# A change to a kernel

A Trainium2 kernel in Tile. Each change is traced through the code before it is run; then its result is given, and at the end why.

## The inputs

From the reference program:

~~~python
D_MODEL = 1024
BATCH = 1
SEQ = 256
DEPTH = 2
CTX_LEN = 256
GRID_W = 64
EPS = 1e-6
BR_WIDTH = D_MODEL // 2
N_BRANCH = 3
DA_SUB = 64
DA_VDIM = 2 * DA_SUB
DA_HEADS = BR_WIDTH // DA_VDIM
DA_QK = DA_HEADS * 2 * DA_SUB
BLOCK_Q = 128
ROPE_BASE = 10000.0
ROPE_NF = DA_SUB // 4
HY_WIDTH = BR_WIDTH
HY_SHORT = 3
HY_BANDS = 16
HY_EMB = 1 + 2 * HY_BANDS
HY_HIDDEN = 64
HY_TARGET = 1e-2
HY_FAST_DECAY = 0.3
HY_SLOW_DECAY = 1.5
HY_MIN_DECAY = math.log(HY_TARGET) / HY_SLOW_DECAY
HY_MAX_DECAY = math.log(HY_TARGET) / HY_FAST_DECAY
GM_WIDTH = BR_WIDTH
GM_GROUPS = 8
GM_CHUNK = 128
COL_K = 0
COL_V = COL_K + DA_QK
COL_Q = COL_V + BR_WIDTH
COL_GA = COL_Q + DA_QK
COL_HY = COL_GA + BR_WIDTH
COL_GB = COL_HY + 3 * HY_WIDTH
COL_GM = COL_GB + BR_WIDTH
COL_GC = COL_GM + 2 * GM_WIDTH
COL_MG = COL_GC + BR_WIDTH
COL_END = COL_MG + N_BRANCH * D_MODEL
N_HEADS = 16
HEAD_DIM = 64
ATTN_DIM = N_HEADS * HEAD_DIM
ROT_DIM = HEAD_DIM // 4
ROPE_THETA = 500000.0
D_FF = 2816
def setup_inputs(seed=0):
    out = dict(first_inputs(seed))
    for name, value in second_inputs(seed + 1).items():
        if name != "x":
            out[name + "_2"] = value
    return out
def setup_inputs(seed=0):
    import zlib
    import numpy as np
    out = dict(_drawn_inputs(seed))
    spreads = {}
    factors = {'da_lambda': 5.81,
     'da_subln': 4.72,
     'hy_short_b': 3.471,
     'gm_ln_g': 8.0,
     'gm_ln_b': 8.0,
     'gm_bs': 2.708,
     'ffn1_norm_2': 5.003,
     'mix_norm_2': 7.568,
     'ffn2_norm_2': 5.536,
     'kv_norm_2': 8.0,
     'final_norm_2': 2.722}
    for name, (base, spread) in spreads.items():
        noise = np.random.default_rng([zlib.crc32(name.encode()), seed]).standard_normal(out[name].shape)
        drawn = base * np.exp(spread * noise) if base else spread * noise
        out[name] = __import__('jax').numpy.asarray(drawn.astype(out[name].dtype))
    for name, factor in factors.items():
        out[name] = (out[name] * factor).astype(out[name].dtype)
    return out
~~~

## The kernel

This version passes the check below. Parts that the changes do not touch are left out, as marked.

~~~python
import math
from contextlib import ExitStack, nullcontext
import numpy as np
import concourse.bass as bass
import concourse.tile as tile
from concourse import mybir
from concourse.masks import make_identity
from concourse._compat import with_exitstack
F32 = mybir.dt.float32
F32R = mybir.dt.float32r
BF16 = mybir.dt.bfloat16
AF = mybir.ActivationFunctionType
# ... lines 13 to 17 left out
GAP = 2600.0
# ... lines 19 to 23 left out
def model(ctx: ExitStack, tc: tile.TileContext, I, COL, out, dump=None):
# ... lines 25 to 28 left out
    wp = ctx.enter_context(tc.tile_pool(name="weights", bufs=1))
    psA = ctx.enter_context(tc.tile_pool(name="psA", bufs=4, space=bass.MemoryType.PSUM))
    psB = ctx.enter_context(tc.tile_pool(name="psB", bufs=1, space=bass.MemoryType.PSUM))
    def bank(shape=(128, 512), tag="aux"):
        return psB.tile(list(shape), F32, name=tag, tag=tag, bufs=2 if tag == "aux" else 1)
    def mbank():
        return psA.tile([128, 512], F32, name="mm", tag="mm")
    bg, owed = [], [0.0]
    def step():
        try:
            owed[0] += next(bg[0])
        except StopIteration:
            bg.pop(0)
    def tick(ns):
        owed[0] = max(owed[0] - ns, 0.0) if bg else 0.0
        if bg and owed[0] == 0.0:
            step()
    def drain():
        while bg:
            step()
        owed[0] = 0.0
# ... lines 50 to 53 left out
    def col(name, l=None, n=None):
        o, w = COL[name if l is None else f"{name}{l}"]
        return cols[:, o:o + w] if n is None else cols[:, o + n:o + n + 1]
    mhalf = keep.tile([128, 8], F32, name="mhalf")
    POOL.memset(mhalf, -0.5)
    def xtile(shape=(128, 2, 1024), dt=F32):
        return keep.tile(list(shape), dt, name="xs", tag="xs")
    pool = ctx.enter_context(tc.tile_pool(name="work", bufs=1))
    def w2(shape=(128, 512)):
        return pool.tile(list(shape), F32, name="w2", tag="w2", bufs=4)
    def pm(shape=(128, 512)):
        return pool.tile(list(shape), F32, name="pm", tag="pm", bufs=3)
    def sqd(shape=(128, 256)):
        return pool.tile(list(shape), F32, name="sqd", tag="sqd", bufs=2)
    def small(w=1, tag="small"):
        return pool.tile([128, w], F32, name=tag, tag=tag, bufs=8)
    def slot(tag, shape, dt=F32):
        return pool.tile(shape, dt, name=tag, tag=tag, bufs=1)
# ... lines 72 to 78 left out
        raw = rawalloc.pop(0) if rawalloc else wp.tile([128, 4, 512], F32, name="raw", tag="raw", bufs=2)
# ... lines 80 to 82 left out
    def wload(W, k0, kbn, c0, n):
        raw = rawload(W, k0, kbn, c0, n)
        got = []
        for s in range(0, kbn, 2):
# ... lines 87 to 90 left out
                hi = wp.tile([128, 2, 512], F32R, name="hi", tag="hi", bufs=4)
# ... lines 92 to 94 left out
            got.append([(k0 + s + i, hi[:, i, :n], lo[:, i, :n]) for i in range(m)])
# ... lines 96 to 101 left out
    def lin(W, KB, c0, n, xs_, evac, tmajor=0, last=None, ready=lambda t: None):
# ... lines 103 to 109 left out
        if 2 * tmajor < KB:
            for t in range(len(xs_)):
                ready(t)
# ... lines 113 to 126 left out
        for t in range(len(xs_)):
            ready(t)
# ... lines 129 to 132 left out
    def linT(W, KB, c0, nb, movs, T, evac, mid=None):
        per = 512 // T
        ps = [mbank() for _ in range((nb + per - 1) // per)]
        for k0 in range(0, KB, 4):
# ... lines 137 to 141 left out
            for which in [[p] for p in parts] if k0 == 0 and mid else [parts]:
                if k0 == 0 and mid and which[0] is parts[1]:
# ... lines 144 to 167 left out
        raw = rawalloc.pop(0) if rawalloc else wp.tile([128, 4, 512], F32, name="raw", tag="raw", bufs=2)
# ... lines 169 to 171 left out
            hi = wp.tile([128, 2, 512], F32R, name="hi", tag="hi", bufs=4)
# ... lines 173 to 195 left out
    def rsqrt(a, b, eps, tag="rstd"):
        r = pool.tile([128, 1], F32, name=tag, tag=tag, bufs=8 if tag == "rstdb" else 6)
        if b is None:
# ... lines 199 to 201 left out
        powers.append(POOL.tensor_tensor(r, r, mhalf[:, :1], op=OP.pow))
        return r
    def norm_rstd(src, xn):
        s2 = small(2)
        for q in range(2):
            ACT.activation(xn[q], src[:, q * 512:(q + 1) * 512], AF.Square, scale=1.0 / 32, accum_out=s2[:, q:q + 1])
        return rsqrt(s2[:, 0:1], s2[:, 1:2], EPS, "rstdb")
# ... lines 209 to 211 left out
        hi, lo = halves_of(h)
# ... lines 213 to 216 left out
        hi, lo = halves_of(h)
# ... lines 218 to 225 left out
    def first():
# ... lines 227 to 244 left out
        def ada(l, js, mod, full=False):
            for j in js:
                ps = mbank() if full is False else bank()
                for k0 in (0, 4):
                    if full is not False:
                        raw = full.pop(0) if isinstance(full, list) else rawload(I["ada_w"][l], k0, 4, j * 512, 512)
                        quad = [(k0 + i, raw[:, i, :]) for i in range(4)]
                    else:
                        quad = []
                        for i, tag in enumerate(("hi", "lo")):
                            raw = wp.tile([128, 2, 512], F32, name=tag, tag=tag, bufs=4)
                            kk = k0 + 2 * i
                            SP.dma_start(raw, I["ada_w"][l][kk * 128:(kk + 2) * 128, j * 512:(j + 1) * 512]
                                         .rearrange("(k p) n -> p k n", p=128))
                            quad += [(kk, raw[:, 0, :]), (kk + 1, raw[:, 1, :])]
                    for i, (kb, w) in enumerate(quad):
                        last_ada[0] = PE.matmul(ps[32 * i:32 * i + 32, :], lhsT=cfull[:, kb, :], rhs=w,
                                            start=k0 == 0, stop=k0 == 4)
                with tc.high_priority():
                    half = [sqd(), sqd()]
                    for i, r in enumerate(half):
                        (ACT.copy if i else DVE.tensor_copy)(r, ps[:, i * 256:(i + 1) * 256])
                    for b in range(4):
                        c = slice(b * 128, (b + 1) * 128)
                        PE.transpose(ps[:, c], half[b // 2][:, (b % 2) * 128:(b % 2 + 1) * 128], ident)
                    pc = small(8, "sum").rearrange("p (b u) -> p b u", u=2)
                    DVE.tensor_reduce(pc, ps.rearrange("p (b g r) -> p b r g", g=4, r=32)[:, :, 0:3:2, :],
                                      axis=AX.X, op=OP.add)
                    d = mod[:, j // 2, (j % 2) * 4:(j % 2) * 4 + 4, :]
                    bias = col("ada_b", l)[:, j * 4:j * 4 + 4].unsqueeze(2).to_broadcast([128, 4, 2])
                    DVE.tensor_tensor(d, pc, bias, op=OP.add)
                    if j >= 2:
                        g = col("norm_pre", l)[:, (j % 2) * 4:(j % 2) * 4 + 4]
                        DVE.scalar_tensor_tensor(d, d, 1.0, g.unsqueeze(2).to_broadcast([128, 4, 2]),
                                                 op0=OP.add, op1=OP.mult)
        def cond_rows():
            cf = crow.rearrange("p u k -> p (u k)")
            for i in range(4):
                c = cf[:, i * 512:(i + 1) * 512]
                t = w2()
                ACT.activation(t, c, AF.Tanh, scale=0.5)
                DVE.scalar_tensor_tensor(c, t, 1.0, c, op0=OP.add, op1=OP.mult)
        def cond_cols(jobs, place):
            blocks = [(job, b) for job in jobs for b in range(4)]
            loaded = []
            for i in range(len(blocks) + 2):
                if i < len(blocks):
                    (l, n, nu, d), b = blocks[i]
                    wt = place()
                    SP.dma_start(wt, I["ada_t"][l][(n + b) * 128:(n + b + 1) * 128, :])
                    loaded.append(wt)
                if i >= 2:
                    (l, n, nu, d), b = blocks[i - 2]
                    wt = loaded.pop(0)
                    for u in range(nu):
                        junk = pool.tile([128, 1024], BF16, name="w2", tag="w2", bufs=4)
                        DVE.tensor_tensor_reduce(junk, wt, crow[:, u, :], scale=0.5, scalar=0.0, op0=OP.mult, op1=OP.add,
                                                 accum_out=d[:, b, u:u + 1])
                    if b == 3:
                        bias = col("ada_b", l)[:, n:n + 4].unsqueeze(2).to_broadcast([128, 4, nu])
                        DVE.tensor_tensor(d[:, :, :nu], d[:, :, :nu], bias, op=OP.add)
                        if 8 <= n < 16:
                            g = col("norm_pre", l)[:, n - 8:n - 4]
                            DVE.scalar_tensor_tensor(d, d, 1.0, g.unsqueeze(2).to_broadcast([128, 4, 2]), op0=OP.add, op1=OP.mult)
                    yield 2200.0 * nu
                else:
                    yield GAP
        def gate_cols(mod):
            return mod[:, 2].rearrange("p (j b) u -> p j b u", j=2)
        def ada_gate(l, cols_, gt):
            npb = []
            for j in range(2):
                npb.append(w2())
                SP.dma_start(npb[j], I["norm_post"][l:l + 1, j * 512:(j + 1) * 512].partition_broadcast(128))
            yield 2 * GAP
            for j in range(2):
                for u in range(gt.shape[1]):
                    ps = transpose4([cols_[:, j, b, u:u + 1].to_broadcast([128, 128]) for b in range(4)])
                    DVE.tensor_tensor(gt[:, u, j * 512:(j + 1) * 512], ps.rearrange("p a b -> p (a b)"), npb[j], op=OP.mult)
                    yield GAP
        def reduced_sin(a, n, ps, b, f):
            DVE.tensor_scalar(a, ps, b, f, op0=OP.add, op1=OP.mult)
            M = 12582912.0
            DVE.tensor_scalar(n, a, 0.15915494309189535, M, op0=OP.mult, op1=OP.add)
            DVE.tensor_scalar(n, n, -M, None, op0=OP.add)
            for c_ in (6.28125, 0.0019350051879882812, 3.019916050561733e-07):
# ... lines 331 to 341 stand in the diff
            SP.dma_start(w2_, I["hy_f_w2"][l])
            w3 = st([128, 2, 512], F32)
            SP.dma_start(w3[:64], I["hy_f_w3"][l].rearrange("k (c n) -> k c n", c=2))
            room = st([128, 2, 512], F32)
# ... lines 346 to 352 stand in the diff
                with after():
# ... lines 354 to 360 stand in the diff
            for tb in range(2):
                h = [(wk[:, 0, :], room[:, 1, :])[tb], wk[:, 1, :]]
                for c in range(2):
                    ps = bank()
# ... lines 365 to 371 stand in the diff
                    DVE.tensor_tensor(f, h[0], h[1], op=op)
                    split(D[0][:, tb, :], D[1][:, tb, :], f)
# ... lines 374 to 380 stand in the diff
                    for b in range(4):
                        PE.matmul(pk[:, b, :], lhsT=h2[:, b * 128:(b + 1) * 128], rhs=ones[:, 0:2],
                                  start=tb == 0 and b == 0, stop=tb == 1 and b == 3, skip_group_check=True)
            rk = pool.tile([128, 4], F32, name="rk", tag="rk")
# ... lines 385 to 396 stand in the diff
                D = A if i < 2 else B
                ps = bank()
                c = slice(i * 128, (i + 1) * 128)
                with after():
# ... lines 401 to 407 stand in the diff
                    PE.matmul(ps[0:1, :], lhsT=Fh[:, tb, 256:257], rhs=A[hl][:, tb, :],
                              start=tb == 0 and hl == 0, stop=tb == 1 and hl == 1)
            DVE.tensor_copy(K256, Ksp[:, 0, :])
            DVE.tensor_copy(K256[0:1, :], ps[0:1, :])
            DVE.memset(Ksp[0:1, 2, :], 0.0)
            D, G = st([128, 2, 512]), st([128, 2, 4, 128])
# ... lines 414 to 420 stand in the diff
            for q in range(2):
                DVE.tensor_scalar(xn[q], src[:, q * 512:(q + 1) * 512], r, None, op0=OP.mult)
                yield q, transpose4([xn[q][:, i * 128:(i + 1) * 128] for i in range(4)], ("tr", "po")[q])
        def modulate(xh, mod, u, h, k0):
            for k in range(k0, k0 + 4, 2):
                f = w2((128, 2, 256))
                for i in range(2):
                    if i:
                        ACT.activation(f[:, i, :], xh[:, k + i, :], AF.Identity, scale=mod[:, 1, k + i, u:u + 1],
                                       bias=mod[:, 0, k + i, u:u + 1])
                    else:
                        DVE.tensor_scalar(f[:, i, :], xh[:, k + i, :], mod[:, 1, k + i, u:u + 1],
                                          mod[:, 0, k + i, u:u + 1], op0=OP.mult, op1=OP.add)
                split(h[:, 0, k:k + 2, :], h[:, 1, k:k + 2, :], f)
        rests = []
        def make_h(src, j, mod, u, h):
            xn = [pm(), pm()]
            r = norm_rstd(src, xn)
            for q in range(2):
                DVE.tensor_scalar(xn[q], src[:, q * 512:(q + 1) * 512], r, None, op0=OP.mult)
            def rest():
                yield (5000, 1000, 6000, 4000)[2 * u + j]
                for q in range(2):
                    with tc.high_priority():
                        with tc.issue_after(last_mm[0].ins):
                            ps = transpose4([xn[q][:, i * 128:(i + 1) * 128] for i in range(4)], ("tr", "po")[q])
                        f = w2((128, 4, 128))
                        for i in range(4):
                            kb = 4 * q + i
                            if i % 2:
                                ACT.activation(f[:, i, :], ps[:, i, :], AF.Identity, scale=mod[:, 1, kb, u:u + 1],
                                               bias=mod[:, 0, kb, u:u + 1])
                            else:
                                DVE.tensor_scalar(f[:, i, :], ps[:, i, :], mod[:, 1, kb, u:u + 1],
                                                  mod[:, 0, kb, u:u + 1], op0=OP.mult, op1=OP.add)
                        split(*unit_dst(h, j, q), f)
                    if q: yield 0
            rests.append(rest())
            bg.append(rests[-1])
        def made(n):
            while any(r in bg for r in rests[:n]):
                step()
        def silu2(ps):
            t = w2()
            if len(ps.shape) == 3:
                t = t[:, :ps.shape[1] * ps.shape[2]].rearrange("p (b t) -> p b t", t=ps.shape[2])
            ACT.activation(t, ps, AF.Tanh, scale=0.5)
            DVE.scalar_tensor_tensor(t, t, 1.0, ps, op0=OP.add, op1=OP.mult)
            return t
        spec = []
        def layer(l, hs, last, hooks, mid=None, beside=None):
            W = I["w_in"][l]
            nu = 1 if last else 2
            T = 256 * nu
            movs = [(0, 256, unit_T(hs[0]))] if last else [(0, 512, lambda kb: (H[:, :, 0, kb, :], H[:, :, 1, kb, :]))]
            toks = [unit_tok(h, t) for h in hs[:nu] for t in range(2)]
            alltoks = [unit_tok(h, t) for h in hs for t in range(2)]
            def zT(c0, evac, mid=None):
                linT(W, 8, c0, 4, movs, T, evac, mid)
            if last:
                ux = slot("s0", [128, 2, 4, T])
                u_, x0 = ux[:, 0], ux[:, 1]
            else:
                u_ = slot("s0", [128, 4, T])
            def conv(blk, ps, y):
                sw = [col(f"sw{l}_{j}", n=blk) for j in range(3)]
                z = w2()[:, :T]
                ACT.activation(z, ps, AF.Copy)
                ACT.activation(y, z, AF.Identity, scale=sw[1], bias=col("sb", l, blk))
                y3 = y.rearrange("p (u t) -> p u t", t=256)
                z3 = z.rearrange("p (u t) -> p u t", t=256)
                DVE.scalar_tensor_tensor(y3[:, :, 1:], z3[:, :, :255], sw[0], y3[:, :, 1:], op0=OP.mult, op1=OP.add)
                DVE.scalar_tensor_tensor(y3[:, :, :255], z3[:, :, 1:], sw[2], y3[:, :, :255], op0=OP.mult, op1=OP.add)
            def conv_to(blk, dst):
                def f(b0, m, ps):
                    for i in range(m):
                        conv(blk + b0 + i, ps[:, i, :], dst[:, b0 + i, :])
                return f
            zT(CHY + 512, conv_to(4, u_), mid)
            def v_evac(b0, m, ps):
# ... lines 501 to 505 left out
            def spectra():
# ... lines 507 to 509 left out
                for u in range(nu):
# ... lines 511 to 514 left out
                    eos.append(eo)
                yield 3 * GAP
                for u, eo in enumerate(eos):
                    for i in range(2):
# ... lines 519 to 521 left out
                        yield GAP
                    Yh = slot("s2", [128, 4, 512], F32R) if last else xtile((128, 4, 512), F32R)
                    Yl = [pool.tile([128, 2, 512], F32R, name=n, tag=n) for n in ("wh", "wl")]
                    for p in range(2):
                        U = []
                        for i in (p, 2 + p):
# ... lines 528 to 531 left out
                            U.append(ps)
# ... lines 533 to 540 left out
                        yield (3, 5)[p] * GAP
                    ends = []
                    for fs in ((0, 3), (1, 2)):
# ... lines 544 to 546 left out
                        ends.append(ps)
# ... lines 548 to 551 left out
                    yield 3 * GAP
                    for b0 in (0, 2):
# ... lines 554 to 561 left out
                        yield 2 * GAP
            conv_ = spectra()
            bg.append(conv_)
# ... lines 565 to 604 left out
            def heads():
                on.append(slot("s1", [128, 4, T]) if last else xtile((128, 4, T)))
                gap = GAP
                units = [(h, t) for h in range(4) for t in range(2 * nu)]
                stacks = {}
                def stack(h):
# ... lines 611 to 613 left out
                    for d, src, n, by in ((kst, k_, 512, 1.0), (qa, q_, T, 0.125)):
# ... lines 615 to 619 left out
                        yield gap
# ... lines 621 to 623 left out
                def scores(h, t):
# ... lines 625 to 629 left out
                    for m in range(2):
# ... lines 631 to 636 left out
                        p_.append(pe)
# ... lines 638 to 664 left out
                yield from stack(0)
                s = w = o = None
                for n in range(len(units) + 2):
                    s2 = s
                    s = None
                    if n < len(units):
                        s = scores(*units[n])
                        yield gap
                    if s2:
                        w = weights(*s2)
                        yield gap
# ... lines 676 to 678 left out
                    if w:
                        o = values(*w)
                        w = None
                        yield gap
                    if n + 1 < len(units) and units[n + 1][0] != units[n][0]:
                        yield from stack(units[n + 1][0])
            heads_ = heads()
            bg.append(heads_)
            if beside:
                bg.append(beside())
            if not last:
                x0 = slot("s1", [128, 4, T])
# ... lines 691 to 695 left out
            while conv_ in bg:
# ... lines 697 to 702 left out
            vt = slot("s2", [128, 4, 512])
# ... lines 704 to 750 left out
            def merge(i, gh, gl, first_, last_):
                gm = [(0, T, lambda kb: (gh[:, kb, :], gl[:, kb, :]))]
                for n in range(2):
                    sg = mg[:, 8:12, :] if last else slot("s1" if i else "s0", [128, 4, T])
# ... lines 755 to 757 left out
                    while later:
# ... lines 759 to 761 left out
                    def wb_evac(b0, m, ps):
# ... lines 763 to 775 left out
                        elif last_:
                            later.append(to_h)
# ... lines 778 to 780 left out
            def gpair(i):
# ... lines 782 to 786 left out
                return slot("s8", [128, 4, T], F32R), slot(("s0", "", "s7")[i], [128, 4, T], F32R)
# ... lines 788 to 791 left out
            while heads_ in bg:
# ... lines 793 to 805 left out
            drain()
            return [H[:, u] for u in range(nu)]
        def tail(l, hm, gt, res, done):
            nu = len(hm)
            toks = [unit_tok(h, t) for h in hm for t in range(2)]
            ssq = [small(2) for _ in toks]
            y = slot("s45", [128, len(toks), 1024])
            def ev(n):
                def f(t, ps):
                    u, j = divmod(t, 2)
                    c = slice(n * 512, (n + 1) * 512)
                    ACT.activation(y[:, t, c], ps, AF.Square, scale=1.0 / 32, accum_out=ssq[t][:, n:n + 1])
                    DVE.tensor_tensor(y[:, t, c], ps, gt[:, u, c], op=OP.mult)
                    if n == 1:
                        r = rsqrt(ssq[t][:, 0:1], ssq[t][:, 1:2], 16 * EPS)
                        for c in (slice(0, 512), slice(512, 1024)):
                            DVE.scalar_tensor_tensor(res[u][:, j, c], y[:, t, c], r, res[u][:, j, c], op0=OP.mult, op1=OP.add)
                        done(u, j)
                return f
            room, room2 = slot("mg", [128, 4, 2, 512], F32R), slot("s0", [128, 2, 2, 512], F32R)
            more = [(room[:, 0], room[:, 1]), (room[:, 2], room[:, 3]), (room2[:, 0], room2[:, 1]),
                    tuple(slot(t, [128, 2, 512], F32R) for t in ("wh", "wl"))]
            W = I["w_out"][l]
            if nu == 2:
                for n in range(2):
                    lin(W, 8, n * 512, 512, toks, ev(n), tmajor=4 * n, last=more if n else None)
                return
            ps = [[mbank() for _ in toks] for _ in range(2)]
            def go(t, n, halves):
                for half in halves:
                    for kb, hi, lo in half:
                        mm3(ps[n][t], *toks[t](kb), hi, lo, kb == 0, kb == 7)
                    tick(1300)
            parts = [(n, wload(W, k0, 4, n * 512, 512)) for k0, n in ((0, 0), (0, 1))]
            hlalloc.extend(more)
            parts += [(n, wload(W, k0, 4, n * 512, 512)) for k0, n in ((4, 0), (4, 1))]
            for t in range(2):
                for i, (n, halves) in enumerate(parts):
                    go(t, n, halves)
                    if i > 1:
                        with tc.high_priority():
                            ev(n)(t, ps[n][t])
        def newmod():
            return pool.tile([128, 4, 8, 2], F32, name="mod", tag="mod", bufs=2)
        cs = slot("s45", [128, 2, 1024])
        xh = [slot("s7", [128, 8, 256]), slot("s8", [128, 8, 256])]
        mod0, mod1 = newmod(), newmod()
        big = slot("mg", [128, 2, 4, 512])
        rawalloc.append(slot("s1", [128, 4, 512]))
        held = [slot("s0", [128, 4, 512]), slot("s2", [128, 4, 512]), big[:, 0], big[:, 1]]
        hs = [H[:, 0], H[:, 1]]
        def norm0(u, s):
            for j in range(2):
                for q, ps in normT(s[:, j, :]):
                    ACT.activation(xh[u][:, 4 * q:4 * q + 4, j * 128:(j + 1) * 128], ps, AF.Copy)
        ada(0, (0,), mod0)
        norm0(0, xs)
        ada(0, (2,), mod0, True)
        early.append(wload(I["w_in"][0], 0, 4, CHY + 512, 512))
        SP.dma_start(cs, cin)
        with tc.issue_after(last_split[0].ins):
            modulate(xh[0], mod0, 0, hs[0], 0)
        norm0(1, cs)
        modulate(xh[1], mod0, 1, hs[1], 0)
        bg.append(hyena_filter(0))
        def mid0():
            rawalloc.extend(held)
            raws = [rawload(I["ada_w"][0], k0, 4, j * 512, 512) for j in (1, 3) for k0 in (0, 4)]
            with tc.high_priority():
                ada(0, (1, 3), mod0, raws)
            return lambda: tc.issue_after(last_ada[0].ins)
        def mid1():
            for u in range(2):
                modulate(xh[u], mod0, u, hs[u], 4)
        mid = mid0, mid1, [(u * 256, 256, unit_T(h)) for u, h in enumerate(hs)]
        rope = pool.tile([128, 2, 2, 64], F32, name="rope", tag="rope")
        gt = []
        def beside0():
            cond_rows()
            yield GAP
            jobs = [(1, 4 * j, 2, mod1[:, j // 2, (j % 2) * 4:(j % 2) * 4 + 4, :]) for j in range(4)]
            jobs += [(0, 16 + 4 * j, 2, gcols[0][:, j]) for j in range(2)]
# ... lines 888 to 895 stand in the diff
        hm = layer(0, hs, False, hooks, mid, beside0)
        xs = xtile()
        SP.dma_start(xs, xin)
        res = [xs, slot("s7", [128, 2, 1024])]
# ... lines 900 to 906 stand in the diff
        room = slot("mg", [128, 4, 1024])
        places = iter([room[:, i % 4, :] for i in range(8)])
        gcols[0] = gate_cols(mod1)
        bg.append(cond_cols([(1, 16 + 4 * j, 1, gcols[0][:, j]) for j in range(2)], lambda: next(places)))
        def gt1():
            gt.append(slot("s2", [128, 1, 1024]))
            bg.append(ada_gate(1, gcols[0], gt[0]))
        hm = layer(1, hs, True, [lambda: None] * 4 + [gt1])
        g1 = slot("s8", [128, 1024])
        SP.dma_start(g1, I["ffn1_norm_2"][0:1].partition_broadcast(128))
        then = norm_to_h(xs, g1)
        tail(1, hm, gt[0], [xs], lambda u, j: then(j))
        dump("xs1", xs)
        return xs
    rs, pending = {}, {}
    def scaled(x, g, j, r):
        xn = [w2(), w2()]
        for q in range(2):
            c = slice(q * 512, (q + 1) * 512)
            DVE.scalar_tensor_tensor(xn[q], x[:, j, c], r, g[:, c], op0=OP.mult, op1=OP.mult)
        return xn
    def normed(x, g, j):
        with tc.high_priority():
            rs[j] = norm_rstd(x[:, j], [w2(), w2()])
            return scaled(x, g, j, rs[j])
    def turned(xn, h, j):
        for q in range(2):
            with tc.issue_after(last_mm[0].ins):
                ps = transpose4([xn[q][:, i * 128:(i + 1) * 128] for i in range(4)], ("tr", "po")[q])
            split(*unit_dst(h, j, q), ps)
    def norm_to_h(x, g):
        def f(j):
            xn = normed(x, g, j)
            def rest():
                yield (4500, 2000)[j]
                with tc.high_priority():
                    turned(xn, H[:, 0], j)
                yield 0.0
            pending[j] = rest()
            bg.append(pending[j])
        return f
    def ready(j):
        while pending.get(j) in bg:
            step()
    def second(xs):
        rot = pool.tile([128, 2, 2, 16], F32, name="rot", tag="rope")
        SP.dma_start(rot, I["rot"])
        gains = [0]
        def gain(row):
            gains[0] ^= 1
            g = slot(("s2", "s1")[gains[0]], [128, 1024])
            SP.dma_start(g, row.partition_broadcast(128))
            return g
        def ffn(Wg, Wu, Wd, beside, then):
            h = H[:, 0]
            if beside:
                bg.append(beside())
            toks = [unit_tok(h, t) for t in range(2)]
            hid = [slot(n, [128, 2, 8, 256], F32R) for n in ("mg", "s45")] + [H[:, 1]]
            sg = {}
            def g0_evac(t, ps):
                sg[t] = w2()
                ACT.activation(sg[t], ps, AF.Silu)
            def u0_evac(t, ps):
                DVE.tensor_tensor(sg[t], sg[t], ps, op=OP.mult)
                pt = transpose4([sg[t][:, i * 128:(i + 1) * 128] for i in range(4)])
                split(*unit_dst(hid[0], t, 0), pt)
            lin(Wg, 8, 0, 512, toks, g0_evac, tmajor=4, ready=ready)
            lin(Wu, 8, 0, 512, toks, u0_evac)
            for n0 in range(512, DFF, 256):
                g, u = w2((128, 2, 256)), pm((128, 2, 256))
                def g_evac(b, ps):
                    joined(g[:, b], ps)
                    if b:
                        ACT.activation(g, g, AF.Silu)
                linM(Wg, n0, h, g_evac)
                def u_evac(b, ps):
                    joined(u[:, b], ps)
                    if b:
                        DVE.tensor_tensor(u, u, g, op=OP.mult)
# ... lines 987 to 990 left out
            drain()
            then = then()
            ht = [lambda kb, t=t: unit_tok(hid[kb // 8], t)(kb % 8) for t in range(2)]
            rawalloc.append(slot("s0", [128, 4, 512]))
# ... lines 995 to 1014 left out
        def attention(hkv, hq, Wk, ck, Wv, cv, Wq, cq, mask, Wo, then):
            tq = [unit_tok(hq, t) for t in range(2)]
            tkv = tq if hkv is hq else [unit_tok(hkv, t) for t in range(2)]
# ... lines 1018 to 1021 left out
            def proj(W, c0, toks, d, scale, rotate, tmajor):
# ... lines 1023 to 1026 left out
                lin(W, 8, c0, 512, toks, f, tmajor, ready=ready if toks is tq else lambda t: None)
# ... lines 1028 to 1035 left out
            def kstacks(hf):
                for g in range(2):
# ... lines 1038 to 1040 left out
                    yield GAP2
            def heads(hf):
                for g in range(2):
# ... lines 1044 to 1047 left out
                    yield GAP2
                pT = pTs[hf] = [short[:, hf], slot(("s1", "s0")[hf], [128, 4, 4, 128])]
# ... lines 1050 to 1072 left out
                for u in [(t, g, i) for t in range(2) for g in range(2) for i in range(2)] + [None] * 2:
                    if len(begun) == 2 or not u:
                        weights(*begun.pop(0))
                    if u:
                        begun.append((*u, scores(*u)))
                    yield GAP2
            def values(hf):
                pT = pTs[hf]
                for t in range(2):
# ... lines 1082 to 1088 left out
                    yield GAP2
            pTs = {}
            short = slot("s2", [128, 2, 4, 2, 128])
            for hf in range(2):
                k[hf] = proj(Wk, ck + hf * 512, tkv, st([128, 2, 512], F32), 1.0, True, 0 if hf else 4)
                bg.append(kstacks(hf))
                q[hf] = proj(Wq, cq + hf * 512, tq, st([128, 2, 512], F32), 0.125, True, 0)
                bg.append(heads(hf))
            for hf in range(2):
                v[hf] = proj(Wv, cv + hf * 512, tkv, slot(("wh", "wl")[hf], [128, 2, 512]), 1.0, False, 0)
                bg.append(values(hf))
# ... lines 1100 to 1116 left out
            drain()
            then = then()
            for n in ("s45", None, "s7", "s8"):
                room = slot(n, [128, 2, 2, 512], F32R) if n else second_half(2, 2, 512)
                hlalloc.append((room[:, 0], room[:, 1]))
# ... lines 1122 to 1141 left out
        hkv = slot("s7", [128, 8, 256], F32R), slot("s8", [128, 8, 256], F32R)
        def shared():
            g = gain(I["kv_norm_2"].unsqueeze(0))
            for j in range(2):
                turned(scaled(xs, g, j, rs[j]), hkv, j)
                yield GAP
# ... lines 1148 to 1173 left out
    hi = _round12(x)
# ... lines 1175 to 1183 left out
    rope = np.stack([cs, sn], 1).astype(np.float32)
# ... lines 1185 to 1221 left out
def _layout(inp):
    parts, at, n = [], {}, 0
    def put(name, v):
# ... lines 1225 to 1229 left out
        parts.append(v)
        at[name] = (n, v.shape[1])
# ... lines 1232 to 1262 left out
    arrays, at = _arrays(inputs)
    I = {n: nc.dram_tensor(f"in_{n}", a.shape, F32, kind="ExternalInput").ap() for n, a in arrays.items()}
# ... lines 1265 to 1269 left out
~~~

## The check

Each version is built for the chip and then run in the instruction-level simulator with its race detector on. The run must end, and the outputs must be finite and agree with the reference within bounds. A version can fail by a data race, a semaphore race, a deadlock, NaN or inf, wrong values, a read of memory that it has not written, or a refusal by the build. The simulator fills memory that was never written with NaN and refuses most reads of bytes that still belong to an earlier tile. Tile gives a tile its slot at its first write; tiles of one tag take their slots in the order in which the code first writes them, while other ready work may be reordered; a deadlock over slots is found when the kernel is built. The race detector takes semaphore waits and drains, with what follows from them, as order. Queue order serves between TensorE's matmuls and transposes, except in the row-tile case below; on another engine it does not order a compute instruction's write after an earlier compute instruction's read, whatever the distance. It also counts as data races, when nothing orders them, two engines on one PSUM bank and 32-partition quadrant, reads included; two matmuls from different row tiles of one tiling mode into one bank and quadrant; and two Pool instructions in which different Q7 cores both read or both write the same 16 partitions, the cores being counted from each operand's start partition. A wait on an engine's compute instruction covers its earlier compute instructions. Most reads of SBUF or PSUM bytes last written under another tensor's name are refused, padding included.

## Change 1, to the kernel above

~~~diff
--- before.py
+++ after.py
@@ -331,11 +331,12 @@
                 DVE.scalar_tensor_tensor(a, n, -c_, a, op0=OP.mult, op1=OP.add)
             DVE.tensor_scalar(a, a, 3.1415925, -3.1415925, op0=OP.min, op1=OP.max)
             ACT.activation(a, a, AF.Sin)
-        def hyena_filter(l):
+        def hyena_filter(l, ready=None):
             after = nullcontext if l else lambda: tc.issue_after(last_mm[0].ins)
+            gap = (GAP, GAP / 2)[l]
             if l == 0:
-                yield 5 * GAP
-            wk = slot(("s1", "s2")[l], [128, 4, 512])
+                yield 5 * gap
+            wk = slot(("s1", "s8")[l], [128, 4, 512])
             zt, w1, w2_ = wk[:33, 2, 0:256], wk[:33, 1, 0:64], wk[:64, 1, 64:128]
             SP.dma_start(zt, I["zt"])
             SP.dma_start(w1, I["hy_f_w1"][l])
@@ -346,7 +347,7 @@
             win = [w2(), w2()]
             for tb in range(2):
                 SP.dma_start(win[tb], I["win"][:, tb, :])
-            yield 3 * GAP
+            yield 3 * gap
             hid, hid2 = wk[:64, 0, 0:256], wk[:64, 3, 0:256]
             for i, (w, x, a) in enumerate(((w1, zt, hid), (w2_, hid, hid2))):
                 ps = bank()
@@ -354,7 +355,9 @@
                     PE.matmul(ps[0:64, 0:256], lhsT=w, rhs=x, start=True, stop=True)
                 reduced_sin(a, wk[:64, 3 * i, 256:512], ps[0:64, 0:256], col(f"hy_f_b{i + 1}_", l)[0:64],
                             col(f"hy_f_freq{i}_", l)[0:64])
-                yield 3 * GAP
+                yield 3 * gap
+            while ready is not None and not ready:
+                yield GAP
             A = [pool.tile([128, 2, 512], F32R, name=n, tag=n) for n in ("wh", "wl")]
             B = [st([128, 2, 512]), st([128, 2, 512])]
             fs = [wk[:, 2, :], room[:, 0, :]]
@@ -365,7 +368,7 @@
                     with after():
                         PE.matmul(ps, lhsT=hid2[:, tb * 128:(tb + 1) * 128], rhs=w3[:64, c, :], start=True, stop=True)
                     DVE.tensor_tensor(h[c], ps, win[tb], op=OP.mult)
-                    yield GAP
+                    yield gap
                 if tb == 0:
                     DVE.memset(h[1][0:1, :], 0.0)
                 for D, op, f in ((A, OP.add, fs[0]), (B, OP.subtract, fs[1])):
@@ -374,7 +377,7 @@
                 for hc in h:
                     ACT.activation(hc, hc, AF.Square)
                 DVE.tensor_tensor(h[0], h[0], h[1], op=OP.add)
-            yield 2 * GAP
+            yield 2 * gap
             pk = bank((128, 4, 2), "po")
             with after():
                 for tb, h2 in enumerate((wk[:, 0, :], room[:, 1, :])):
@@ -385,12 +388,12 @@
             kk = small(4)
             DVE.tensor_copy(kk.unsqueeze(2), pk[:, :, 0:1])
             POOL.tensor_tensor(rk, kk, mhalf[:, :4], op=OP.pow)
-            yield 2 * GAP
+            yield 2 * gap
             Fh, Fl = st([128, 2, 512]), st([128, 2, 512])
             with after():
                 POOL.dma_start(Fh, I["Fh"])
                 POOL.dma_start(Fl, I["Fl"])
-            yield 2 * GAP
+            yield 2 * gap
             Ksp = slot(("s2", "s1")[l], [128, 4, 512])
             K256 = pool.tile([128, 512], F32, name="K256", tag="K256")
             for i in range(4):
@@ -401,7 +404,7 @@
                     for tb in range(2):
                         mm3(ps, Fh[:, tb, c], Fl[:, tb, c], D[0][:, tb, :], D[1][:, tb, :], tb == 0, tb == 1)
                 ACT.activation(Ksp[:, i, :], ps, AF.Copy)
-                yield GAP
+                yield gap
             ps = bank()
             for tb in range(2):
                 for hl in range(2):
@@ -414,7 +417,7 @@
             POOL.dma_start(D, I["D"])
             POOL.dma_start(G, I["G"])
             spec[:] = [D, G, Ksp, K256, rk]
-            yield GAP
+            yield gap
         def normT(src):
             xn = [pm(), pm()]
             r = norm_rstd(src, xn)
@@ -888,8 +891,6 @@
             yield from cond_cols(jobs, lambda: st([128, 1024], F32))
         gcols = [gate_cols(mod0)]
         def gt0():
-            drain()
-            list(hyena_filter(1))
             gt.append(slot("s2", [128, 2, 1024]))
             bg.append(ada_gate(0, gcols[0], gt[0]))
         hooks = [lambda: None] * 4 + [gt0]
@@ -900,7 +901,10 @@
         SP.dma_start(res[1], cin)
         def done0(u, j):
             make_h(res[u][:, j, :], j, mod1, u, hs[u])
+        ready = []
+        bg.append(hyena_filter(1, ready))
         tail(0, hm, gt[0], res, done0)
+        ready.append(0)
         made(2)
         dump("xs0", xs)
         gt.clear()
~~~

### Trace

1. The diff in order.
   - The `hyena_filter` head gains `ready=None` and `gap`; for l=1 the `wk` slot moves from tag "s2" to "s8" (8 KiB per partition).
   - The pacing yields become `gap`. They touch no memory.
   - A spin `while ready is not None and not ready: yield GAP` stands before `A` (tags "wh", "wl"), the `B` tiles, the "po" bank `pk`, `kk = small(4)`, and `Ksp` ("s1").
   - `gt0` loses `drain()` and `list(hyena_filter(1))`.
   - Before `tail(0)`, `ready = []` and `bg.append(hyena_filter(1, ready))` are added; after it, `ready.append(0)`.

2. Does the pacing alter anything? `gap = (GAP, GAP / 2)[l]` gives 2600.0 for l=0, the old value, and 1300.0 for l=1. Pacing only moves trace positions. Closed.

3. Is "s8" free for `wk`? Its last visible user is `gpair`, `slot("s8", [128, 4, T], F32R)`, inside layer 0, which ends with `drain()`. The tail uses "s45", "mg", "s0", "wh", "wl", while `res[1]` takes "s7" and `gt[0]` takes "s2". With T=512 the old "s8" tile is 4·512·4 = 8192 bytes, and `wk` is also 8192. No collision. The move off "s2" is needed because `gt[0]` is read there during the tail. Closed.

4. Does removing `drain()` from `gt0` let `ada_gate` read unfinished gate columns? `gcols[0]` is written by `beside0`, which layer 0 appended to `bg` before `hooks[4]` can append `ada_gate`. `step` runs only `bg[0]`, so `bg` is first in, first out, and layer 0's final `drain()` finishes both before the tail. Closed by `owed[0] += next(bg[0])`.

5. Do "wh"/"wl" clash with the tail? `more` holds tiles of those tags, created in the tail. The filter's `A` stands after the spin, which leaves only once `ready.append(0)` has run after `tail`. So A's first writes follow the tail's in code order and need nothing later to release the tail's tiles. Closed.

6. Does the spin end at trace time? `drain()` during the tail would loop for ever, but the nu=2 branch shows only `lin` calls, and lin's printed lines do not drain. After `ready.append(0)`, `made(2)` steps `bg[0]` onward. It ends as far as the printed lines show.

7. What queues behind the filter? `bg` is empty after layer 0, so the filter is `bg[0]`. In the tail, `done0` calls `make_h` four times (m1 to m4), each doing `bg.append(rests[-1])`. The filter cannot finish before `ready`, so no `rest()` runs during the tail. The trace order is therefore m1, m2, m3, m4, then the filter from `A` to `spec[:]`, then r1 and r2 under `made(2)`. Formerly the rests had no filter in front of them in `bg`.

8. Tag "pm", bufs=3. Each `make_h` does `xn = [pm(), pm()]`, first written in `norm_rstd` by the Square. Name the tiles p1,p2 (m1), p3,p4 (m2), p5,p6 (m3), p7,p8 (m4). p1, p2, p3 fill the slots.
   - p4 needs p1 released, by r1's q=0 transposes into bank "tr".
   - p5 needs p2 released, by r1's q=1 transposes into bank "po".
   
   These readers are later in the code. Does that alone deadlock? Other ready work may be reordered, so r1 may go ahead, if nothing it needs waits on p4 or p5. That has to be tested.

9. r1 q=0: the "tr" bank is not used by the filter, whose banks are `bank()` ("aux") and "po". Its `issue_after(last_mm[0].ins)` names a matmul traced before it, perhaps one of the filter's; the lines setting `last_mm` are left out. The spectrum matmuls need A, B and Fh, not `kk`. So p1 can be released and p4 written, and m2 proceeds.

10. r1 q=1: "po" has one buffer (`bufs=2 if tag == "aux" else 1`). The filter's `pk = bank((128, 4, 2), "po")` comes earlier in the code than r1's "po" tile, so r1's first write must follow pk's first write and pk's release. pk's reader is `DVE.tensor_copy(kk.unsqueeze(2), pk[:, :, 0:1])`. That instruction must run before r1 q=1.

11. When may `kk` be written? `kk = small(4)` has tag "small", bufs=8. Tiles of that tag in the tail: `ssq = [small(2) for _ in toks]` gives four, and `s2 = small(2)` in `norm_rstd` gives four, one per `make_h`. kk is the ninth, its slot released by an `ssq` tile. Is the space the question? No, the `ssq` tiles are freed after their `rsqrt`. But first writes within a tag go in code order, so kk's first write must come after the s2 of m3 and of m4.

12. m3's s2 is first written by `ACT.activation(xn[q], src[...], AF.Square, ..., accum_out=s2[:, q:q + 1])`. For q=0 the same instruction first-writes p5. By step 8, p5 needs p2 released, which needs r1 q=1. The circle is:
   - m3's Square (p5 and s2) waits for r1's q=1 transposes to release p2;
   - those wait for the "po" bank held by pk;
   - pk waits for the copy into kk;
   - kk waits, in tag order, behind m3's s2.
   
   Every link is a slot or tag order, so reordering ready work does not break it.

13. Could the old order have the same circle? There the filter ran to its end inside `gt0`, with pk and kk written before any `make_h`, and in the tail `bg` held only the rests. The new placement alone puts pk and kk between the pm writers and their readers. Could priority help? `tc.high_priority()` in `rest` does not free a bank that pk must take first.

14. Remaining: `win` holds two of four "w2" slots until the spin ends, and the filter's reads of them precede the rests' `f` tiles in code, so that link points forward. `Ksp` in "s1" is written after the tail, which uses no "s1". The definition of `st` is left out, so its rotation is not judged.

15. Weighing: no unordered access or unwritten read was found, and the slot moves for "s8", "wh" and "wl" close. The circle through "pm", "po" and "small" is certain on every schedule under in-order first writes, and would be met while the kernel is built. The forecast is a deadlock over slots; the residual doubt is in left-out lines such as the inside of `transpose4`.

Verdict before the run: it deadlocks (chance of passing: 7 in 100).

### Result

The version deadlocked.

~~~text
DeadlockException: Deadlock detected!
Tile rot_8252 (needed by I-8253, InstDMACopy from kernel.py::957) is waiting for a slot of tag 'rope' of pool 'work' (bufs=1); all of that tag's slots are held by rope_274.
Tile hi_5062 (needed by I-5064, InstActivation from kernel.py::76) is waiting for a slot of tag 'hi' (without tag= or offset=, a tile's tag is its name) of pool 'weights' (bufs=4); all of that tag's slots are held by hi_4924, hi_4928, hi_4982, hi_4986.
Tile raw_5270 (needed by I-5271, InstDMACopy from kernel.py::80) is waiting for a slot of tag 'raw' (without tag= or offset=, a tile's tag is its name) of pool 'weights' (bufs=2); all of that tag's slots are held by raw_5060, raw_5118.
Tile K256_9772 (needed by I-9773, InstDMACopy from kernel.py::1023) is waiting for a slot of tag 'K256' (without tag= or offset=, a tile's tag is its name) of pool 'work' (bufs=1); all of that tag's slots are held by K256_4825.
Tile po_4882 (needed by I-4883, InstMatmult from kernel.py::193) is waiting for a slot of tag 'po' (without tag= or offset=, a tile's tag is its name) of pool 'psB' (bufs=1); all of that tag's slots are held by po_4807.
Tile pm_4722 (needed by I-4725, InstActivation from kernel.py::207) is waiting for a slot of tag 'pm' (without tag= or offset=, a tile's tag is its name) of pool 'work' (bufs=3); all of that tag's slots are held by pm_4640, pm_4681, pm_4721.
If the tiles on a line above must be live at the same time, raise bufs= for their tag or give some of them another tag.
  line 1270, in kernel: with tile.TileContext(nc) as tc:
~~~

## Trying a fix

Steps 10 to 12 found the circle: po_4807 is `pk`, po_4882 the rest's second bank, and pm_4722 the second Square's tile in a `make_h`. `kk` waits behind a later `make_h`'s `s2`. The repair unhooks `pk`'s copy from tag "small"; `rk` can receive it.

~~~diff
--- before.py
+++ after.py
@@ -386,7 +386,6 @@
                                   start=tb == 0 and b == 0, stop=tb == 1 and b == 3, skip_group_check=True)
             rk = pool.tile([128, 4], F32, name="rk", tag="rk")
-            kk = small(4)
-            DVE.tensor_copy(kk.unsqueeze(2), pk[:, :, 0:1])
-            POOL.tensor_tensor(rk, kk, mhalf[:, :4], op=OP.pow)
+            DVE.tensor_copy(rk.unsqueeze(2), pk[:, :, 0:1])
+            POOL.tensor_tensor(rk, rk, mhalf[:, :4], op=OP.pow)
             yield 2 * gap
             Fh, Fl = st([128, 2, 512]), st([128, 2, 512])
~~~

`rk` has its own tag, last read in layer 0, so `pk` drains without any `make_h` and the rests get "po". No space is added, and `rsqrt` already uses the in-place power. K256_4825 held suggests that the filter's other tiles get through. The remaining risk is layer 1: the filter's yields raise `owed`, so the third and fourth rests are traced later, against left-out lines. Chance of passing: 72 in 100.

The patched version passed the check.

The pass confirms that the link through `kk` closed the circle: with it gone, `pk` is freed without any `make_h`. The patch cures the fault and keeps the filter ahead of the rests. It gives up the separate tile: `pk` now also waits for the earlier `rk` to be released. That its last read is in layer 0, and how a larger `owed` acts in layer 1, rested on left-out lines. The patched version was not run on a chip.

## Why change 1 failed

The rule is that tiles of one tag are first written in the order in which the code writes them, as the check states; other ready work may be reordered, but not across that order. In the first kernel `list(hyena_filter(1))` ran inside `gt0`, before any `make_h`, so `kk` stood ahead of every `s2` that `make_h` takes.

On a chip. The build stops while the instructions are being ordered, so no program exists and nothing reaches a chip.

The trace in hindsight. The forecast was right, and steps 10 to 12 decided it with the right chain of tags. Two details are false. Step 8: "p5 needs p2 released"; the holders include `pm_4721`, likely p5, so p5 was placed, likely in a slot freed by a q=0 transpose of r2, and the stuck tile is p6. Step 12: "m3's Square (p5 and s2) waits" and "behind m3's s2"; the stuck Square is m3's second, I-4725, m3's `s2` was first written with p5, and `kk` waits behind m4's `s2`. The doubt about `transpose4` is settled as far as its "po" tile waiting on `pk`. Steps 6 and 9 rested on left-out lines of `lin` and `last_mm`; the patched version leaves the spin in place and passes, so the spin does end.

To carry over. When a queued background generator is moved ahead of work that others append behind it, list each tag that it shares with other work, whatever the tag's number of buffers, and check whether freeing a slot needs a tile whose tag order stands behind writers still waiting for that queued work.
